# A change to a kernel

A Trainium2 kernel in Tile. Each change is traced through the code before it is run; then its result is given, and at the end why.

## The inputs

From the reference program:

~~~python
D_MODEL = 1024
BATCH = 1
SEQ = 512
DEPTH = 1
CTX_LEN = 256
GRID_W = 64
N_HEADS = 16
N_KV_HEADS = 4
GROUP = N_HEADS // N_KV_HEADS
HEAD_DIM = D_MODEL // N_HEADS
ATTN_WIDTH = N_HEADS * HEAD_DIM
KV_WIDTH = N_KV_HEADS * HEAD_DIM
WINDOW = 128
Q_BLOCK = 128
ROPE_BASE = 10000.0
CONV_WIDTH = D_MODEL
CONV_SIZE = 3
N_EXPERTS = 16
EXPERT_FF = D_MODEL
CAPACITY_FACTOR = 2
N_MOD = 6
IN_WIDTH = ATTN_WIDTH + 2 * KV_WIDTH + 3 * CONV_WIDTH + 2 * D_MODEL
EPS = 1e-6
NEG_INF = -1e30
CHUNK = 64
EXPAND = 2
E_A = EXPAND * D_MODEL // 2
E_B = EXPAND * D_MODEL // 2
A_GROUPS = 8
A_BLOCK = 128
B_GROUPS = 8
CONV_WIDTH_2 = 31
PLE_DIM = 256
NORM_EPS = 1e-6
LN_EPS = 1e-5
N_IN = 3 * E_A + 3 * E_B + 2 * D_MODEL
SPLIT_IDX = [E_A, 2 * E_A, 3 * E_A, 3 * E_A + E_B, 3 * E_A + 2 * E_B,
             3 * E_A + 3 * E_B, 3 * E_A + 3 * E_B + D_MODEL]
_drawn_inputs = setup_inputs
def setup_inputs(seed=0):
    out = dict(first_inputs(seed))
    for name, value in second_inputs(seed + 1).items():
        if name != "x":
            out[name + "_2"] = value
    return out
def setup_inputs(seed=0):
    import zlib
    import numpy as np
    out = dict(_drawn_inputs(seed))
    spreads = {}
    factors = {'ctx': 4.488,
     'b_mod': 2.902,
     'norm1_g': 6.328,
     'attn_sink': 8.0,
     'norm2_g': 28.949,
     'final_norm_g': 2.942,
     'b_in_2': 5.691,
     'a_ln_g_2': 22.746,
     'a_ln_b_2': 56.334,
     'a_bs_2': 8.874,
     'b_conv_b_2': 8.0,
     'b_gn_g_2': 16.178,
     'b_gn_b_2': 43.548,
     'ple_norm_g_2': 38.319,
     'c_ctx': 2.89}
    for name, (base, spread) in spreads.items():
        noise = np.random.default_rng([zlib.crc32(name.encode()), seed]).standard_normal(out[name].shape)
        drawn = base * np.exp(spread * noise) if base else spread * noise
        out[name] = jnp.asarray(drawn.astype(out[name].dtype))
    for name, factor in factors.items():
        out[name] = (out[name] * factor).astype(out[name].dtype)
    return out
~~~

## The kernel

This version passes the check below. Parts that the changes do not touch are left out, as marked.

~~~python
from contextlib import ExitStack
import numpy as np
import concourse.bass as bass
import concourse.tile as tile
from concourse import mybir
from concourse._compat import with_exitstack
F32 = mybir.dt.float32
F32R = mybir.dt.float32r
BF16 = mybir.dt.bfloat16
AF = mybir.ActivationFunctionType
OP = mybir.AluOpType
PSUM = bass.MemoryType.PSUM
T, D, L, HD, NE, CAP = 512, 1024, 256, 64, 16, 64
KT = D // 128
NT = T // 128
NEG = -1e30
def _layout(*parts):
    out, off = {}, 0
    for name, n in parts:
        out[name] = slice(off, off + n)
# ... lines 21 to 23 left out
CL = _layout(("ident", 128), ("sel", 2), ("tok", NT), ("iota", 64),
             ("cos", NT * HD), ("sin", NT * HD), ("mask", 896), ("cmask", 128))
def _constants():
    c = np.zeros((128, CL["total"]), np.float32)
    p = np.arange(128)
    c[:, CL["ident"]] = np.eye(128, dtype=np.float32)
# ... lines 30 to 36 left out
    ang = np.concatenate([ar, ar, ac, ac], -1)
    sgn = np.where((np.arange(64) % 32) < 16, np.float32(-1), np.float32(1))
    c[:, CL["cos"]] = np.cos(ang).reshape(NT, 128, 64).transpose(1, 0, 2).reshape(128, -1)
    c[:, CL["sin"]] = (np.sin(ang) * sgn).reshape(NT, 128, 64).transpose(1, 0, 2).reshape(128, -1)
    q, k = p[:, None], p[None, :]
    prev = np.where(k >= q, 0.0, NEG).astype(np.float32)
    nxt = np.where(k <= q, 0.0, NEG).astype(np.float32)
    z = np.zeros((128, 128), np.float32)
    z2 = np.zeros((128, 256), np.float32)
    c[:, CL["mask"]] = np.concatenate([z2, prev, z, nxt, z2], 1)
    c[:, CL["cmask"]] = ((q // 64) >= (k // 64))
    c[:, CL["iota"]] = np.arange(1, 65)[None]
    return c
@with_exitstack
def tile_two_blocks(ctx: ExitStack, tc: tile.TileContext, a, out):
    nc = tc.nc
    ACT, DVE, PE, POOL, SP = nc.scalar, nc.vector, nc.tensor, nc.gpsimd, nc.sync
    ctx.enter_context(tc.manual_schedule())
    cp = ctx.enter_context(tc.tile_pool(name="cp", bufs=1))
    bp = ctx.enter_context(tc.tile_pool(name="bp", bufs=11))
    wp = ctx.enter_context(tc.tile_pool(name="wp", bufs=2))
    dp = ctx.enter_context(tc.tile_pool(name="dp", bufs=1, space=bass.MemoryType.DRAM))
    def big(name, shape, dt=F32):
        return bp.tile([128] + shape, dt, name=name, tag="B")
    def flat(name):
        v = a[name]
        if len(v.shape) > 1:
            names = " ".join(f"d{i}" for i in range(len(v.shape)))
            v = v.rearrange(f"{names} -> ({names})")
        return v
    def rows(name):
        v = flat(name)
        return v.rearrange("(r p) -> r p", p=128), v.shape[0] // 128
    def brow(name, off, n):
        return bass.AP(tensor=a[name].tensor, offset=a[name].offset + off, ap=[[0, 128], [1, n]])
    kvp = ExitStack()
# ... lines 73 to 80 stand in the diff
        return cur["ps"].tile([128, 1024], F32, name=name, tag="s2", bufs=1)
    nc0 = CL["cos"].start
    cst = cp.tile([128, nc0], F32, name="cst")
    ACT.dma_start(out=cst, in_=a["consts"][:, 0:nc0])
    def C(name):
        s = CL[name]
        return cst[:, s] if s.stop <= nc0 else cst2[:, s.start - nc0:s.stop - nc0]
    ident = C("ident")
    vc = ep.tile([16, 128], F32, name="vc", tag="vc", bufs=1)
    x_d = a["x"][0].rearrange("(t p) d -> p t d", p=128)
    xb = [big(f"x{i}", [2, D]) for i in range(2)]
    cb = big("ctx", [2, D])
    SP.dma_start(out=xb[0], in_=x_d[:, 0:2])
    for i, n in enumerate(("c", "c_ctx")):
        SP.dma_start(out=vc[8 * i:8 * i + 8], in_=rows(n)[0])
    SP.dma_start(out=xb[1], in_=x_d[:, 2:4])
    groups = [["norm1_g", "b_mod", "conv_w", "norm2_g", "b_conv_b_2", "b_gn_g_2", "b_gn_b_2",
               "final_norm_g", "norm_g_2"],
              ["b_in_2", "a_ln_g_2", "a_ln_b_2"]]
    col, used = {}, []
    vt_ = big("vrows", [4, 128])
    vt = [vt_[:, i] for i in range(4)]
    loads = []
    for gi, g in enumerate(groups):
        r = 0
        for n in g:
            v, k = rows(n)
            loads.append((vt[gi][r:r + k], v))
            col[n] = (gi, r)
            r += k
        used.append(r)
    cw_rows, _ = rows("b_conv_w_2")
    c1 = 128 - used[1]
    loads += [(vt[1][used[1]:128], cw_rows[0:c1]), (vt[2], cw_rows[c1:c1 + 128]),
              (vt[3][0:248 - 128 - c1], cw_rows[c1 + 128:248])]
    for d_, v in loads[:2]:
        ACT.dma_start(out=d_, in_=v)
# ... lines 118 to 124 left out
    cols = [cp.tile([128, 128], F32, name=f"cols{gi}") for gi in range(4)]
    def column(name, i, n=1):
        gi, r = col[name]
        return cols[gi][:, r + i:r + i + n]
    def ctap(tap, ct):
        r = tap * 8 + ct
        gi, r = (1, used[1] + r) if r < c1 else ((2, r - c1) if r < c1 + 128 else (3, r - c1 - 128))
        return cols[gi][:, r:r + 1]
# ... lines 133 to 143 left out
    def rstd(dst, src, n, eps):
        DVE.tensor_scalar(dst, src, 1.0 / n, eps, op0=OP.mult, op1=OP.add)
        power(dst)
    zer = ep.tile([1, 512], BF16, name="zer", tag="zer", bufs=1)
    DVE.memset(zer, 0.0)
    def warm(n):
        p_ = bank()
# ... lines 151 to 154 left out
    class Weights:
# ... lines 156 to 159 left out
        def load(self, upto):
            while self.nd <= min(upto, len(self.specs) - 1):
                w, c0 = self.specs[self.nd][:2]
# ... lines 163 to 165 left out
                SP.dma_start(out=raw, in_=w[:, c0:c0 + n].rearrange("(k p) n -> p k n", p=128))
                self.raw[self.nd] = raw
                self.nd += 1
        def begin(self):
# ... lines 170 to 179 left out
            if kind in self.allocs:
                hi, lo = self.allocs[kind](sh)
            else:
                hi = wp.tile([128] + sh, F32R, name="wh", tag="wh")
                lo = wp.tile([128] + sh, F32R, name="wl", tag="wl")
            self.parts[i] = (hi, lo)
            self.load(i + 2)
            return raw, hi, lo
        def steps(self, i, n=4, lo_engine=None):
# ... lines 189 to 191 left out
            def step(j, second):
                if not st:
                    st.extend(self.begin())
                raw, hi, lo = st
                k = raw.shape[1] // n
                ks = slice(k * j, k * j + k)
                if second:
                    (lo_engine or DVE).tensor_tensor(lo[:, ks], raw[:, ks], hi[:, ks].bitcast(F32), op=OP.subtract)
                else:
                    ACT.activation(hi[:, ks], raw[:, ks], AF.Copy)
            return [lambda j=j: step(j // 2, j % 2) for j in range(2 * n)]
        def split(self, upto):
            while self.ns <= min(upto, len(self.specs) - 1):
                for f in self.steps(self.ns):
# ... lines 206 to 214 left out
    class Split:
# ... lines 216 to 221 left out
        def hi(self, k, s=slice(None)):
            return self.h[k // self.per][:, k % self.per, s]
        def lo(self, k, s=slice(None)):
            return self.l[k // self.per][:, k % self.per, s]
        def put(self, k, src, s=slice(None)):
            ACT.activation(self.hi(k, s), src, AF.Copy)
            DVE.tensor_sub(self.lo(k, s), src, self.hi(k, s).bitcast(F32))
    def mm3(ps, ah, al, bh, bl, first, last):
        PE.matmul(ps, ah, bh, start=first, stop=False)
        PE.matmul(ps, ah, bl, start=False, stop=False)
        PE.matmul(ps, al, bh, start=False, stop=last)
    def gemm_ct(ps, w, m, xs, nk=KT):
        wh, wl = w
        ms = slice(m * 128, m * 128 + 128)
        for k in range(nk):
            mm3(ps, wh[:, k, ms], wl[:, k, ms], xs.hi(k), xs.lo(k), k == 0, k == nk - 1)
            yield
    def gemm_tc(ps, w, t, xs, nk=KT):
        wh, wl = w
        ts = slice(t * 128, t * 128 + 128)
        for k in range(nk):
            mm3(ps, xs.hi(k, ts), xs.lo(k, ts), wh[:, k], wl[:, k], k == 0, k == nk - 1)
# ... lines 244 to 248 left out
    class Filler:
        def __init__(self):
            self.q, self.late, self.acc, self.steps = [], [], 0.0, 0
        def add(self, gen):
            self.q.append(gen)
        def defer(self, steps, fn):
            self.late.append([steps, fn])
# ... lines 256 to 262 left out
        def fill(self, n):
            while n > 0 and self.q:
                try:
                    next(self.q[0])
                    n -= 1
                    self.steps -= 1
# ... lines 269 to 271 left out
        def share(self):
            self.acc += self.steps / self.shares if self.steps > 0 else 0
# ... lines 274 to 285 left out
    F = Filler()
    p_ = bank()
    PE.transpose(p_[:, :16], vc, ident[:16, :16])
# ... lines 289 to 293 left out
    def put_cols(gi, n=128):
        p_ = bank()
        PE.transpose(p_[:, :n], vt[gi][:n], ident[:n, :n])
        ACT.activation(cols[gi][:, :n], p_[:, :n], AF.Copy)
    def mod_rows(w, pool, bufs=2):
        p_ = bank("pb", (256,))
        for k in range(KT):
            j = k % 4
            PE.matmul(p_[32 * j:32 * j + 32], sT[:, k, :], w[:, k], start=(k < 4), stop=(k >= 4),
                      tile_position=(0, 32 * j))
        mr = pool.tile([128, 256], F32, name="mr", tag="mr", bufs=bufs)
        ACT.activation(mr, p_, AF.Copy)
        return mr
    def mod_cols(n, mr):
        p_ = bank("pb", (256,))
        c = 2 * n
        for j in range(2):
            PE.matmul(p_[:, 2 * j:2 * j + 2], mr[:, j * 128:j * 128 + 128], C("sel"), start=True, stop=True)
# ... lines 312 to 316 left out
    ct_ = ep.tile([128, 8, 256], F32, name="ctxT", tag="ctxT", bufs=1)
    def src6(t):
        return xb[t // 2][:, t % 2] if t < 4 else cb[:, t - 4]
    def unit(t0, between=lambda: None):
        ACT.activation(ct_[:, 0:4].rearrange("p a b -> p (a b)"), src6(t0), AF.Square, accum_out=ss[:, t0:t0 + 1])
        DVE.tensor_tensor_reduce(ct_[:, 4:8].rearrange("p a b -> p (a b)"), src6(t0 + 1), src6(t0 + 1), 1.0, 0.0,
                                 op0=OP.mult, op1=OP.add, accum_out=ss[:, t0 + 1:t0 + 2])
        rstd(rs[:, t0:t0 + 2], ss[:, t0:t0 + 2], D, 1e-6)
        between()
        DVE.tensor_scalar(src6(t0), src6(t0), rs[:, t0:t0 + 1], None, op0=OP.mult)
        ACT.activation(src6(t0 + 1), src6(t0 + 1), AF.Copy, scale=rs[:, t0 + 1:t0 + 2])
# ... lines 328 to 333 left out
    for g in range(4):
        if g < 3:
            specs.append((w_in, 256 * (g + 1)))
        for c in (1536, 3584, 2560):
            specs.append((w_in, c + 256 * g))
            if len(mods) > 8:
                specs.append(mods.pop(0))
    for j in range(4):
        for p_ in ((w_in, 4608 + 256 * j), (w_pa1, 256 * j), (w_in, 5632 + 256 * j), (w_pc1, 256 * j)):
            specs.append(p_)
            if j in (1, 2):
                specs.append(mods.pop(0))
# ... lines 346 to 360 left out
    DVE.tensor_copy(identr, ident)
    def xT(k):
        p_ = bank()
        for i in range(4):
            PE.transpose(p_[:, i * 128:i * 128 + 128], src6(i)[:, k * 128:k * 128 + 128], ident)
        if k % 2 or k > 3:
            ACT.activation(xt[k // 4][:, k % 4], p_, AF.Copy)
        else:
            DVE.tensor_copy(xt[k // 4][:, k % 4], p_)
    def cT(k):
        p_ = bank("pb", (2, 256))
        for j in range(2):
            for i in range(2):
                PE.transpose(p_[:, j, i * 128:i * 128 + 128],
                             src6(4 + i)[:, (k + j) * 128:(k + j) * 128 + 128], ident)
        ACT.activation(ct_[:, k:k + 2], p_, AF.Copy)
# ... lines 377 to 379 left out
    def gain1(k0):
        ks = slice(k0, k0 + 2)
        DVE.tensor_scalar(ga1[:, ks], modc[:, 8 + k0:10 + k0, :], 1.0, None, op0=OP.add)
        DVE.tensor_mul(ga1[:, ks], ga1[:, ks], column("norm1_g", k0, 2)[:, :, None].to_broadcast([128, 2, 2]))
    full = ep.tile([128, 2, 512], F32, name="full", tag="full", bufs=1)
    nfull = [0]
    def modulated(dst, t_, k, i):
        sc, sh = ga1[:, k, i:i + 1], modc[:, k, i:i + 1]
        l = full[:, nfull[0] % 2, 0:t_.shape[-1]]
        nfull[0] += 1
        ACT.activation(dst.hi(k), t_, AF.Identity, bias=sh, scale=sc)
        DVE.tensor_scalar(l, t_, sc, sh, op0=OP.mult, op1=OP.add)
        DVE.tensor_sub(dst.lo(k), l, dst.hi(k).bitcast(F32))
    kvc = bank2("kvc")
    def open_sums(banks):
        for p_ in banks:
            PE.matmul(p_, zer[:, 0:128], zer, start=True, stop=False)
        return banks
    def kv_mm(acc, w, k, parts=(2, 0, 1)):
        for z, wz in ((0, 0), (0, 1), (1, 0)):
            for part in parts:
                t0, src = ((0, hx), (2, hx), (0, hc))[part]
                for j in range(2):
                    ts = slice((t0 + j) * 128, (t0 + j) * 128 + 128)
                    PE.matmul(acc[part][:, 256 * j:256 * j + 256], (src.lo if z else src.hi)(k, ts), w[wz][:, k],
# ... lines 405 to 416 left out
    m0 = mod_rows(mws[0], ep)
# ... lines 418 to 421 left out
    mod_cols(0, m0)
# ... lines 423 to 425 left out
    st = W.steps(0)
# ... lines 427 to 443 left out
    m0 = mod_rows(mws[1], ep)
# ... lines 445 to 447 left out
    mod_cols(1, m0)
# ... lines 449 to 454 left out
    st1 = W.steps(1)
    unit(4, lambda: [st1.pop(0)() for _ in range(4)])
    for d_, v in loads[2:]:
        POOL.dma_start(out=d_, in_=v)
# ... lines 459 to 466 left out
    m0 = mod_rows(mws[2], ep)
    m1 = mod_rows(mws[6], ep)
    kvs(vacc, wv, 1, (0, 1))
    mod_cols(2, m0)
# ... lines 471 to 478 left out
    m0 = mod_rows(mws[3], ep)
    m1 = mod_rows(mws[7], ep)
    kvs(kacc, wk, 2, (0, 1, 2))
    mod_cols(3, m0)
# ... lines 483 to 488 left out
    pe_.close()
    kv = kvp.enter_context(tc.tile_pool(name="kv", bufs=1, reuse_waits="tile"))
    sp = pa.enter_context(tc.tile_pool(name="spA", bufs=2, reuse_waits="tile"))
    def rope(ps, t0):
        r = sp.tile([128, 2, 4, 64], F32, name="rope", tag="rope", bufs=1)
        s = sp.tile([128, 2, 4, 64], F32, name="ropes", tag="ropes", bufs=1)
        pv = ps.rearrange("p t (h d) -> p t h d", d=64)
        cs = C("cos").rearrange("p (t d) -> p t d", d=64)[:, t0:t0 + 2, None, :].to_broadcast([128, 2, 4, 64])
        DVE.tensor_mul(r, pv, cs)
        sn = C("sin").rearrange("p (t h z f) -> p t h z f", h=2, z=2, f=16)
        p5 = ps.rearrange("p t (q h z f) -> p t q h z f", h=2, z=2, f=16)
# ... lines 500 to 506 left out
    kT = [kv.tile([128, 2, 768], F32R, name=f"kT{g}", tag=f"kT{g}") for g in range(4)]
    V = kv.tile([128, 6, 256], F32, name="V", tag="V")
    def k_post(part):
# ... lines 510 to 514 left out
        ACT.activation(s8[:, :, 0], k8, AF.Copy)
        DVE.tensor_sub(s8[:, :, 1], k8, s8[:, :, 0].bitcast(F32))
        return kst
    def k_T(part, kst):
        for g in range(4):
# ... lines 520 to 523 left out
            dst = kT[g][:, :, part * 256:part * 256 + 256].rearrange("p z (j q) -> p z j q", j=2)
            ACT.activation(dst, p_.bitcast(F32), AF.Copy)
# ... lines 526 to 531 left out
    W.split(2)
    kst[1] = k_post(1)
    kvs(vacc, wv, 3, (0, 1, 2))
    kst[2] = k_post(2)
    for part in range(3):
        ACT.activation(V[:, 2 * part:2 * part + 2, :], vacc[part], AF.Copy)
    W.load(3)
    sink8 = cp.tile([128, 16], F32, name="sink8")
    DVE.tensor_scalar(sink8, sink, 8.0, None, op0=OP.mult)
    oT = [big(f"oT{i}", [4, 512]) for i in range(2)]
    yT = [big(f"yT{i}", [4, 512]) for i in range(2)]
    qTs = {}
    qdone = [-1]
    lead = [5]
    def ahead(nxt, step):
        if nxt and step >= lead[0]:
            nxt.pop(0)()
    def q_group(g):
        i, w = nextw()
        nxt = W.steps(i + 1)
        qT = big("qT", [4, 512], F32R)
        qTs[g] = qT
        def q_T(tp, qst):
            for hp in range(2):
                p_ = bank("pT", (2, 2, 128), F32R)
                for hh in range(2):
                    for j in range(2):
                        PE.transpose(p_[:, hh, j, :], qst[:, j, 2 * hp + hh].rearrange("p a d -> p (a d)"), identr)
                dst = qT[:, 2 * hp:2 * hp + 2, tp * 256:tp * 256 + 256].rearrange("p i (j q) -> p i j q", j=2)
                ACT.activation(dst, p_.bitcast(F32), AF.Copy)
            if tp:
                qdone[0] = g
        for tp in range(2):
            pq = bank("pq", (2, 256))
            for j in range(2):
                for s, _ in enumerate(gemm_tc(pq[:, j], w, 2 * tp + j, hx)):
                    ahead(nxt, 8 * tp + 4 * j + s)
# ... lines 569 to 576 stand in the diff
        nxt = W.steps(i + 1)
        hooks = hooks or {}
        for m in range(2):
            p_ = bank()
            for s, _ in enumerate(gemm_ct(p_, w, m, xs)):
                ahead(nxt, 8 * m + s)
                for h in hooks.get(8 * m + s, ()):
                    h()
                yield
            post(m, p_)
    WIDE = [(t, h) for h in range(2) for t in range(NT)]
    DEEP = [(0, 0), (1, 0), (0, 1), (1, 1), (2, 0), (2, 1), (3, 0), (3, 1)]
    def tc512(xs, post, order, hooks=None, cut=False, split=True):
        ws, ps = {}, {}
        hooks = hooks or {}
        nxt = []
        for u, (t, h) in enumerate(order):
            if h not in ws:
                i, ws[h] = nextw()
                assert not nxt
                nxt = W.steps(i + 1) if split or not h else []
            pieces = 2 if cut and t == NT - 1 else 1
            if t not in ps:
                ps[t] = [bank() for c in range(pieces)]
            ts = slice(t * 128, t * 128 + 128)
            for c in range(pieces):
                cs = slice(c * 256, c * 256 + 256) if pieces > 1 else slice(0, 512)
                p_ = ps[t][c][:, 0:cs.stop - cs.start]
                for kk in range(4):
                    k = 4 * h + kk
                    mm3(p_, xs.hi(k, ts), xs.lo(k, ts), ws[h][0][:, kk, cs], ws[h][1][:, kk, cs], k == 0,
                        k == KT - 1)
                    if not c:
                        if nxt and (order is WIDE or u > 0 or kk):
                            r = 2 if order is DEEP and 1 not in ws else 1
                            for f in nxt[:r]:
                                f()
                            nxt = nxt[r:]
                        for f in hooks.get(4 * u + kk, ()):
# ... lines 616 to 618 left out
    def mod_hooks(h, dst, add, after):
        w = []
        def step(k):
            if not w:
                w.append(nextw()[1])
            sc = sT[:, 4 * h + k, 0:1]
            if h or k or add:
                DVE.scalar_tensor_tensor(dst, w[0][:, k], sc, dst, op0=OP.mult, op1=OP.add)
            else:
                DVE.tensor_scalar(dst, w[0][:, k], sc, None, op0=OP.mult)
# ... lines 629 to 631 left out
        return hooks
    bmp = cp.tile([128, 32], F32, name="bmp")
    for i, (n, o) in enumerate((("b_mod", 3072), ("b_mod", 4096), ("norm2_g", 0))):
        v_ = bass.AP(tensor=a[n].tensor, offset=a[n].offset + o, ap=[[2, 128], [256, 4], [1, 2]])
        POOL.dma_start(out=bmp[:, 8 * i:8 * i + 8].rearrange("p (q k) -> p q k", k=2), in_=v_)
    def mod_columns(c, acc_):
        p_ = bank("pb", (4,))
        for j in range(4):
            cs = slice(256 * (j // 2) + j % 2, 256 * (j // 2) + 256, 2)
            PE.matmul(p_[:, j:j + 1], acc_[:, cs], onec, start=True, stop=True)
        DVE.tensor_add(modd[:, c - 24:c - 20], p_, bmp[:, c - 24:c - 20])
    def conv_posts(j):
        zt = []
        def post_u(m, p_):
            if not m:
                zt.append(sp.tile([128, 2, 514], F32, name="zs", tag="zs", bufs=1))
                DVE.memset(zt[0][:, :, 0:1], 0.0)
                DVE.memset(zt[0][:, :, 513:514], 0.0)
            zs = zt[0]
            ACT.activation(zs[:, m, 1:513], p_, AF.Copy)
        def post_c(m, p_):
            zs = zt[0]
            ct = 2 * j + m
            y = yT[ct // 4][:, ct % 4]
            DVE.tensor_mul(zs[:, m, 1:513], p_, zs[:, m, 1:513])
            DVE.tensor_scalar(y, zs[:, m, 0:512], column("conv_w", ct), None, op0=OP.mult)
            for tap in (1, 2):
                DVE.scalar_tensor_tensor(y, zs[:, m, tap:tap + 512], column("conv_w", 8 * tap + ct), y,
                                         op0=OP.mult, op1=OP.add)
        def post_b(m, p_):
            y = yT[(2 * j + m) // 4][:, (2 * j + m) % 4]
            DVE.tensor_mul(y, p_, y)
        return post_u, post_c, post_b
    class Block:
        def __init__(self, g, b):
            self.g, self.b = g, b
# ... lines 668 to 701 stand in the diff
            DVE.tensor_add(e4, sink[:, 4 * g:4 * g + 4], self.m4)
            ACT.activation(e4, e4, AF.Exp)
            DVE.tensor_add(sm, sm, e4)
            DVE.reciprocal(sm, sm)
            for i in range(4):
                DVE.tensor_scalar(self.P[i][:, :self.n], self.P[i][:, :self.n], sm[:, i:i + 1], None, op0=OP.mult)
# ... lines 708 to 714 stand in the diff
            if not kk:
                self.po = bank("po", (2, 128))
            g, vi = self.g, self.keys[kk]
            for h in range(2):
                PE.matmul(self.po[64 * h:64 * h + 64], V[:, vi, g * 64:g * 64 + 64], self.pt[kk][:, :, h, :],
                          start=(kk == 0), stop=(kk == self.nk - 1), tile_position=(0, 64 * h))
            if kk == self.nk - 1:
                ACT.activation(oT[g // 2][:, 2 * (g % 2):2 * (g % 2) + 2, self.b * 128:self.b * 128 + 128], self.po,
                               AF.Copy)
        def values(self, c):
            if c % 2:
                return
            for kk in (c - 2, c - 1):
                if kk >= 0:
                    self.value(kk)
            for kk in (c, c + 1):
                if kk < self.nk:
                    self.turn(kk)
        def late(self):
            if self.nk == 5:
                self.value(4)
    def order():
        n = 0
        for g in range(4):
            if g < 3:
                yield q_group(g + 1)
            for post in conv_posts(g):
                hooks = {}
                if n < 8:
                    if n % 2 == 0:
                        macc = sp.tile([128, 512], F32, name="macc", tag="macc", bufs=1)
                    hooks = mod_hooks(n % 2, macc, False, lambda c=24 + 2 * (n - 1), m=macc: mod_columns(c, m))
# ... lines 747 to 752 stand in the diff
    F.run(q_group(0))
    for it in todo:
        F.add(it)
    blocks = [Block(g, b) for g in range(4) for b in range(4)] + [None]
    older = old = None
    F.steps, F.shares = 16 * len(todo), 10 * len(blocks)
    for n, new in enumerate(blocks):
        if new:
# ... lines 761 to 768 stand in the diff
            if not i and older:
                older.late()
            if old:
                old.values(i)
            F.share()
        older, old = old, new
    if older:
        older.late()
    F.drain()
    F.flush()
    pa.close()
    kvp.close()
    gp = ctx.enter_context(tc.tile_pool(name="gp", bufs=1, reuse_waits="tile"))
    pq2 = ExitStack()
    bp2 = pq2.enter_context(tc.tile_pool(name="bp2", bufs=7, reuse_waits="tile"))
    tp = pq2.enter_context(tc.tile_pool(name="tp", bufs=4, reuse_waits="tile"))
    pb = ExitStack()
    cur["ps"] = pb.enter_context(tc.tile_pool(name="psB", bufs=8, space=PSUM, reuse_waits="tile"))
    def big2(name, shape, dt=F32):
        return bp2.tile([128] + shape, dt, name=name, tag="B2")
    def tmp(name="t", shape=(512,), dt=F32):
        return tp.tile([128] + list(shape), dt, name=name, tag="t")
    one = gp.tile([128, 128], F32, name="one")
    DVE.memset(one, 1.0)
    def gate_start(tag, off):
        g_ = gp.tile([128, D], F32, name=tag, tag=tag)
        DVE.memset(g_, 0.0)
        ACT.dma_start(out=g_[0:1], in_=bass.AP(tensor=a["b_mod"].tensor, offset=a["b_mod"].offset + off,
                                               ap=[[0, 1], [1, D]]))
        return g_
    def gate_row(dst):
        p_ = bank()
        PE.matmul(p_, one, dst, start=True, stop=True)
        ACT.activation(dst, p_, AF.Copy)
    os_ = Split("os", 512, big2)
    ys_ = Split("ys", 512)
    mg_ = []
    def bigm(name, shape, dt):
        mg_.append(0)
# ... lines 808 to 819 left out
    def eload(tags):
        for tag in tags.split():
            i = len(etiles)
            if i < len(elist) and not (tag == "wr" and i >= len(elist) - 14):
                w, k, nc_ = elist[i]
                if tag == "X":
# ... lines 826 to 829 left out
                    etiles.append((t_, tag))
# ... lines 831 to 835 left out
                etiles.append(([t_[:, j] for j in range(k)], tag))
# ... lines 837 to 865 left out
    def xrow(t, s=slice(None)):
        return xr[t // 2][:, t % 2, s]
    def half(n):
        return slice(n * 512, n * 512 + 512)
    def dcol(k):
        return slice(256 * (k // 2) + k % 2, 256 * (k // 2) + 256, 2)
    ga2 = cp.tile([128, 8], F32, name="ga2")
    DVE.tensor_scalar(ga2, modd[:, 8:16], 1.0, None, op0=OP.add)
# ... lines 874 to 876 left out
    def router_prep():
        p_ = bank("pb", (16,))
        for k in range(KT):
            PE.matmul(p_, sh2[:, k:k + 1].to_broadcast([128, 128]), wr_[:, k], start=(k == 0), stop=(k == KT - 1))
        DVE.tensor_scalar(rb, p_, -1.0, None, op0=OP.mult)
        DVE.scalar_tensor_tensor(wr_, wr_, -1.0, ga2[:, :, None].to_broadcast([128, KT, 16]), op0=OP.mult, op1=OP.mult)
    aff = gp.tile([128, NT, 32], F32, name="aff")
    DVE.memset(aff, 0.0)
    DVE.tensor_copy(aff[:, :, 16], C("tok"))
# ... lines 886 to 897 left out
    DVE.tensor_scalar(tri, C("mask")[:, 256:384], 0.0, None, op0=OP.is_equal)
    DVE.memset(ones, 1.0)
    def small(name, n):
        return cp.tile([128, n], F32, name=name, tag=name, bufs=2)
# ... lines 902 to 905 left out
    def half_T(t, n):
        p_ = bank("pT", (4, 128))
        for i in range(4):
            PE.transpose(p_[:, i], xrow(t, dcol(4 * n + i)), ident)
        xTs[t] = tmp("xT", (4, 128))
        late = n and t == NT - 1
        for sq in (late, not late):
            if sq:
                ACT.activation(tops, xrow(t, half(n)), AF.Square, accum_out=sq1[:, t, n:n + 1])
            else:
                ACT.activation(xTs[t], p_, AF.Copy)
# ... lines 917 to 930 left out
    def logit(t):
        l = lg[:, t]
        DVE.tensor_add(l, l, pls[t])
        DVE.scalar_tensor_tensor(l, l, s1(t), rb, op0=OP.mult, op1=OP.add)
        mxs[t] = mx = small("mx", 2)
        DVE.tensor_reduce(mx[:, 0:1], l, axis=mybir.AxisListType.X, op=OP.min)
        ACT.activation(l, l, AF.Exp, bias=mx[:, 0:1], scale=-1.0, accum_out=mx[:, 1:2])
    def soft(t):
        sm = mxs[t][:, 1:2]
        DVE.reciprocal(sm, sm)
        DVE.tensor_scalar(aff[:, t, :16], lg[:, t], sm, None, op0=OP.mult)
# ... lines 942 to 949 left out
    def pw_T():
        for k in range(2):
            p_ = bank("pT", (NT, 128))
            for t in range(NT):
                PE.transpose(p_[:, t], pw["p"][:, 0, t * 256 + k * 128:t * 256 + k * 128 + 128], ident)
            ACT.activation(pw["p"][:, 1, k * 512:k * 512 + 512], p_.rearrange("p a b -> p (a b)"), AF.Copy)
    def pw_tile(i):
        t, n = i // 2, i % 2
        p_ = bank("pw")
# ... lines 959 to 962 left out
        if t == 3:
            o = tops if n else affT
            ACT.activation(o, p_, AF.Copy)
            POOL.dma_start(out=pw_d[:, t, half(n)], in_=o)
        else:
            o = pw["p"][:, 0] if t == 2 else xe[:, t].rearrange("p k c -> p (k c)")
            ACT.activation(o[:, half(n)], p_, AF.Copy)
# ... lines 970 to 972 left out
    sums = {}
    def out_quarter(u, n, h, hooks):
        i, w = nextw()
        nxt = W.steps(i + 1) if u < 3 else []
        for t in range(NT):
            ts = slice(t * 128, t * 128 + 128)
            if not h:
                sums[n, t] = bank()
            for kk in range(4):
                k = 4 * h + kk
                mm3(sums[n, t], mg.hi(k, ts), mg.lo(k, ts), w[0][:, kk], w[1][:, kk], k == 0, k == KT - 1)
# ... lines 984 to 986 left out
                for f in hooks.get(16 * u + 4 * t + kk, ()):
# ... lines 988 to 1018 left out
    PE.transpose(pt, aff.rearrange("p t c -> p (t c)"), ident)
    run(gpw)
    pb.close()
    pc = ExitStack()
    psC = pc.enter_context(tc.tile_pool(name="psC", bufs=2, space=PSUM, reuse_waits="tile"))
    cur["ps"] = psC
    def bank3(name):
        return psC.tile([128, 2, 512], F32, name=name, tag="s2", bufs=3)
# ... lines 1027 to 1030 left out
        DVE.max(out=m8, in_=a0)
# ... lines 1032 to 1052 left out
    PE.transpose(rt[:, 0, 0:16], thr.to_broadcast([16, 128]), ident[:16, :16])
# ... lines 1054 to 1057 left out
    PE.matmul(cnt, tri, ge, start=True, stop=False)
# ... lines 1059 to 1063 left out
    DVE.tensor_tensor(pp, ge, cnt, op=OP.mult)
    post = gp.tile([128, NT, 32], F32, name="post", tag="post")
    DVE.tensor_tensor(post[:, :, 0:16], pp[:, :, 0:16], pp[:, :, 16:32], op=OP.add)
# ... lines 1067 to 1070 left out
    def onehot(p):
        Gu[p] = tmp("Gu", (NT, 128))
        DVE.tensor_tensor(Gu[p].rearrange("p t (e s) -> p t e s", e=2),
                          C("iota")[:, None, None, :].to_broadcast([128, NT, 2, 64]),
# ... lines 1075 to 1079 left out
    def gather(*ks):
        for k in ks:
# ... lines 1082 to 1084 left out
            ACT.activation(xe[:, 0, k], p_, AF.Identity, bias=sh2[:, k:k + 1], scale=ga2[:, k:k + 1])
# ... lines 1086 to 1088 left out
    def gates(p):
        p_ = bank("pg", (18,))
# ... lines 1091 to 1095 left out
        for e in range(2):
            es = slice(64 * e, 64 * e + 64)
            DVE.tensor_copy(gt_[es, p:p + 1], p_[es, 2 * p + e:2 * p + e + 1])
        if p:
# ... lines 1100 to 1102 left out
            ACT.activation(r, r, AF.Copy, scale=sl[:, p:p + 1])
    def slots(p, n):
        r = xe[:, p % 2].rearrange("p k c -> p (k c)")
        p_ = bank("pg", (4, 128))
        for i in range(4):
            PE.transpose(p_[:, i], r[:, dcol(4 * n + i)], ident)
        for i in range(4):
            k = 4 * n + i
            DVE.tensor_scalar(xe[:, p % 2, k], p_[:, i], ga2[:, k:k + 1], sh2[:, k:k + 1], op0=OP.mult, op1=OP.add)
    GT = []
    def slots_T(p):
        if not p:
            GT.append(big2("GT", [4, 512], F32R))
        p_ = bank("pg", (512,))
        for t in range(NT):
            PE.transpose(p_[:, t * 128:t * 128 + 128], Gu[p][:, t], ident)
        ACT.activation(GT[0][:, p % 4], p_, AF.Copy)
    def pair_gemm(ps, i0, lhs, side=()):
        for q in range(4):
# ... lines 1122 to 1124 left out
            for kk in range(2):
                k = 2 * q + kk
                for n in range(2):
                    for e in range(2):
                        PE.matmul(ps[64 * e:64 * e + 64, n], lhs(k, e), tiles[e][kk][:, n * 512:n * 512 + 512],
                                  start=(k == 0), stop=(k == KT - 1), tile_position=(0, 64 * e))
# ... lines 1131 to 1135 left out
        p_ = bank("pg")
# ... lines 1137 to 1147 left out
    def put_y(p, py, ns=(0, 1)):
        yt = {}
        for n in ns:
            yt[n] = tmp("yt")
            DVE.scalar_tensor_tensor(yt[n], py[n] if type(py) is list else py[:, n], gt_[:, p:p + 1], g2b[:, half(n)], op0=OP.mult, op1=OP.mult)
            ACT.activation(ybuf[p][:, 0, half(n)], yt[n], AF.Copy)
# ... lines 1154 to 1158 left out
    def xrow2(t, s=slice(None)):
        return xf[t // 2][:, t % 2, s]
    def x2_half(t, n, tile_):
        combine_half(7, t, n)
        DVE.tensor_mul(xrow2(t, half(n)), xrow(t, half(n)), fng[:, half(n)])
        for i, row in enumerate((xrow, xrow2)):
            ACT.activation(tile_("sqx"), row(t, half(n)), AF.Square, scale=D ** -0.5,
                           accum_out=sq4[:, t, n, i:i + 1])
# ... lines 1167 to 1185 left out
    for p in range(8):
# ... lines 1187 to 1205 left out
        for n in range(2):
            p_ = bank("pg", (4, 128))
            for i in range(4):
                PE.transpose(p_[:, i], hb[:, 0, dcol(4 * n + i)], ident)
            d_ = hb[:, 1, n * 512:n * 512 + 512].rearrange("p (a b) -> p a b", b=128)
            if n:
                DVE.tensor_copy(d_, p_)
            else:
                ACT.activation(d_, p_, AF.Copy)
# ... lines 1215 to 1224 left out
        py = bank3("py")
# ... lines 1226 to 1234 left out
        py = [py[:, 0], bank3("py1")[:, 0]]
# ... lines 1236 to 1238 left out
        DVE.tensor_scalar(strip, ident, 0.0, None, op0=OP.mult)
        for z in range(2):
            DVE.tensor_scalar(strip[:, 31 + 32 * z:32 + 32 * z], ident[:, 0:1], 0.0, 1.0 / 128, op0=OP.mult, op1=OP.add)
        DVE.tensor_add(rsel, ident[0:64, 0:8], ident[0:64, 32:40])
        DVE.tensor_scalar(cmat, ident, -1.0 / 128, None, op0=OP.add)
        ybuf[p] = big("yb", [2, D], F32R)
        for n in range(2):
            for q, (k0, nk) in enumerate(lasts[n]):
# ... lines 1247 to 1254 left out
                for k in range(k0, k0 + nk):
                    for e in range(2):
                        PE.matmul(py[n][64 * e:64 * e + 64], hlhs(k, e), tiles[e][k - k0], start=(k == 0),
                                  stop=(k == KT - 1), tile_position=(0, 64 * e))
            if n:
                ylast = hb[:, 0, half(1)]
                DVE.scalar_tensor_tensor(ylast, py[1], gt_[:, p:p + 1], g2b[:, half(1)], op0=OP.mult, op1=OP.mult)
            else:
                put_y(p, py, [n])
    pc.close()
    pq2.close()
    cv = ctx.enter_context(tc.tile_pool(name="cv", bufs=9, reuse_waits="tile"))
    bp3 = ctx.enter_context(tc.tile_pool(name="bp3", bufs=4, reuse_waits="tile"))
    tq = ctx.enter_context(tc.tile_pool(name="tq", bufs=3, reuse_waits="tile"))
    cur["ps"] = ctx.enter_context(tc.tile_pool(name="psD", bufs=8, space=PSUM, reuse_waits="tile"))
# ... lines 1270 to 1277 left out
    def v_chunk(j):
        i, w = nextw()
        nxt = W.steps(i + 1)
        for tp_ in range(2):
# ... lines 1282 to 1286 left out
            d_ = v[tp_][:, :, 256 * j:256 * j + 256]
            DVE.tensor_add(d_, p_, bvb[:, 256 * j:256 * j + 256][:, None, :].to_broadcast([128, 2, 256]))
            ACT.activation(d_, d_, AF.Gelu_apprx_tanh)
# ... lines 1290 to 1293 left out
    def x2_stats(t):
        DVE.scalar_tensor_tensor(ae[:, t, 0:1], sq4[:, t, 0, 0:1], 1e-6, sq4[:, t, 1, 0:1], op0=OP.add, op1=OP.add)
        DVE.tensor_add(ae[:, t, 1:2], sq4[:, t, 0, 1:2], sq4[:, t, 1, 1:2])
        DVE.scalar_tensor_tensor(ae[:, t, 1:2], ae[:, t, 0:1], 1e-6, ae[:, t, 1:2], op0=OP.mult, op1=OP.add)
        power(ae[:, t])
    def x2_diag(t):
        DVE.tensor_scalar(dg[:, t], ident, ae[:, t, 1:2], None, op0=OP.mult)
    def xf_row(t):
        ACT.activation(xrow2(t), xrow2(t), AF.Copy, scale=ae[:, t, 0:1])
    w0 = W.steps(0)
# ... lines 1304 to 1307 left out
    def h2_T(t, k):
        if not t:
            hT[k] = bank("hT", (NT, 128))
        PE.matmul(hT[k][:, t], xrow2(t, slice(k * 128, k * 128 + 128)), dg[:, t], start=True, stop=True)
    def h2_put(k):
        p_ = hT.pop(k).rearrange("p a b -> p (a b)")
        g_ = column("norm_g_2", k)
        ACT.activation(h2.hi(k), p_, AF.Copy, scale=g_)
        DVE.scalar_tensor_tensor(h2.lo(k), p_, g_, h2.hi(k).bitcast(F32), op0=OP.mult, op1=OP.subtract)
# ... lines 1317 to 1338 left out
    def first_chunk(post):
        i, (wh, wl) = 0, W.parts[0]
        ci[0] = 1
        ps = [bank() for m in range(2)]
        nxt = W.steps(1)
        for k in range(KT):
            if k == 6:
                W.parts.pop(0)
            for z, (w_, x_) in enumerate(((wh, h2.hi), (wl, h2.hi), (wh, h2.lo))):
                for m in range(2):
                    PE.matmul(ps[m], w_[:, k, m * 128:m * 128 + 128], x_(k), start=(k == 0 and z == 0),
# ... lines 1350 to 1360 left out
        for m in range(2):
            post(m, ps[m])
# ... lines 1363 to 1372 left out
    def spatial_T(n):
        p_ = bank("pT", (4, 128))
        for g in range(4):
            PE.transpose(p_[:, g], wsb[:, 0, 4 * n + g], ident)
        ACT.activation(wsT[:, 0, 4 * n:4 * n + 4], p_, AF.Copy)
    def spatial_bias(n):
        p2 = bank("pT", (4, 128))
        PE.matmul(p2, one, wsT[:, 0, 4 * n:4 * n + 4], start=True, stop=True)
        for g in range(4):
            DVE.scalar_tensor_tensor(wsT[:, 1, 4 * n + g], p2[:, g], column("a_ln_b_2", 4 * n + g),
                                     wsb[:, 1, 4 * n + g], op0=OP.mult, op1=OP.add)
# ... lines 1384 to 1400 left out
    cin, co = {}, {}
    gsp = gp.tile([128, 2, 512], F32R, name="gsp", tag="g2b")
    def gn_split(src):
        ACT.activation(gsp[:, 0], src, AF.Copy)
        POOL.tensor_tensor(gsp[:, 1], src, gsp[:, 0].bitcast(F32), op=OP.subtract)
    def conv_tap(ct, k):
        def f():
            if k == 0:
                co[ct] = cv.tile([128, 512], F32, name="co", tag="cv")
                DVE.tensor_scalar(co[ct], cin[ct][:, 0:512], ctap(0, ct), column("b_conv_b_2", ct), op0=OP.mult,
                                  op1=OP.add)
            else:
                DVE.scalar_tensor_tensor(co[ct], cin[ct][:, k:k + 512], ctap(k, ct), co[ct], op0=OP.mult, op1=OP.add)
        return f
    def gn_center(ct):
        p_ = bank()
# ... lines 1417 to 1420 left out
        ACT.activation(co[ct], p_, AF.Copy)
# ... lines 1422 to 1427 left out
    def gn_steps(ct):
        return [lambda: gn_split(co[ct]), lambda: gn_center(ct), lambda: gn_split(sqs.pop(ct)), lambda: gn_var(ct)]
    def conv_bg(ct):
        gn = dict(zip((2, 7, 11, 16), gn_steps(ct - 1))) if ct else {}
        for k in range(31):
            BG.append([conv_tap(ct, k), gn.get(k)])
    for j in range(4):
        sg = {}
        def post_g(m, p_):
            sg[m] = tm("sg")
            ACT.activation(sg[m], p_, AF.Sigmoid, bias=column("b_in_2", (AG0 // 128) + 2 * j + m))
        def post_ab(m, p_):
# ... lines 1440 to 1442 left out
            DVE.scalar_tensor_tensor(cin[ct][:, 30:542], p_, column("b_in_2", (AB0 // 128) + ct), sg[m], op0=OP.add,
                                     op1=OP.mult)
# ... lines 1445 to 1459 left out
    def v_shift():
        DVE.scalar_tensor_tensor(vr[:, 1], mv[:, :, 0], -1.0, vr[:, 0], op0=OP.mult, op1=OP.mult)
    def v_norm(t):
        r = v[t // 2][:, t % 2]
        ACT.activation(r, r, AF.Identity, bias=vr[:, 1, t:t + 1], scale=vr[:, 0, t:t + 1])
# ... lines 1465 to 1475 left out
    for j in range(4):
        def post_u(m, p_):
            ct = 2 * j + m
            ACT.activation(ug[:, ct % 4], p_, AF.Gelu_apprx_tanh, bias=column("b_in_2", ct))
        def mixed(m):
# ... lines 1481 to 1487 left out
            DVE.scalar_tensor_tensor(tv, pm, column("a_ln_g_2", ct),
                                     wsT[:, 1, ct][:, None, :].to_broadcast([128, 4, 128]), op0=OP.mult, op1=OP.add)
            DVE.tensor_mul(u_, u_, t_)
        def post_z(m, p_):
            ct = 2 * j + m
            t_ = tm()
            ACT.activation(t_, p_, AF.Silu, bias=column("b_in_2", (ZA0 // 128) + ct))
# ... lines 1495 to 1499 left out
    for j in range(4):
        def post_ga(m, p_):
            ct = 2 * j + m
            ACT.activation(ma[ct // 4][:, ct % 4], p_, AF.Sigmoid, bias=column("b_in_2", (GA0 // 128) + ct))
# ... lines 1504 to 1509 left out
    for j in range(4):
        def post_gb(m, p_):
            ct = 2 * j + m
            ACT.activation(gb[ct // 4][:, ct % 4], p_, AF.Sigmoid, bias=column("b_in_2", (GB0 // 128) + ct))
# ... lines 1514 to 1516 left out
    def gn_rstd():
        rv = tm("rv")[0:64]
        DVE.tensor_scalar(rv, pvar[:64], 1e-5, None, op0=OP.add)
        ACT.activation(rv, rv, AF.Sqrt)
        DVE.reciprocal(rv, rv)
        ACT.activation(rvs, rv, AF.Copy)
# ... lines 1523 to 1527 left out
    for j in range(4):
        def hn(m):
# ... lines 1530 to 1532 left out
            DVE.tensor_mul(co[ct], pr, co[ct])
            ACT.activation(co[ct], co[ct], AF.Silu, bias=column("b_gn_b_2", ct), scale=column("b_gn_g_2", ct))
        def post_zb(m, p_):
            ct = 2 * j + m
            t_ = tm()
            ACT.activation(t_, p_, AF.Silu, bias=column("b_in_2", (ZB0 // 128) + ct))
            DVE.tensor_mul(t_, t_, co[ct])
# ... lines 1540 to 1559 left out
    def norm3(t):
        r = rr[:, t:t + 1]
        DVE.scalar_tensor_tensor(r, sq2[:, t, 0:1], 1e-6, sq2[:, t, 1:2], op0=OP.add, op1=OP.add)
        power(r)
        x3r[t] = [cv.tile([128, 512], F32, name="x3r", tag="cv") for _ in range(2)]
        for n in range(2):
            DVE.scalar_tensor_tensor(x3r[t][n], xrow2(t, half(n)), r, plg[:, half(n)], op0=OP.mult, op1=OP.mult)
    def put_x3(t):
        ts = slice(t * 128, t * 128 + 128)
        for n in range(2):
            p_ = bank("pT", (4, 128))
            for i in range(4):
                PE.transpose(p_[:, i], x3r[t][n][:, i * 128:i * 128 + 128], ident)
            ACT.activation(x4.h[n][:, :, ts], p_, AF.Copy)
            DVE.tensor_sub(x4.l[n][:, :, ts], p_, x4.h[n][:, :, ts].bitcast(F32))
    def post_x3(n, t, cs, p_):
        DVE.tensor_add(xrow2(t, half(n)), p_, xrow2(t, half(n)))
        ACT.activation(tm("jk"), xrow2(t, half(n)), AF.Square, scale=D ** -0.5, accum_out=sq2[:, t, n:n + 1])
# ... lines 1578 to 1593 left out
    def square_x4(t, cs, i):
        ACT.activation(tm("jk")[:, 0:cs.stop - cs.start], xrow2(t, cs), AF.Square, scale=D ** -0.5,
                       accum_out=sq3[:, t, i:i + 1])
    def finish(t):
        r = rr[:, t:t + 1]
        DVE.scalar_tensor_tensor(r, sq3[:, t, 0:1], 1e-6, sq3[:, t, 1:2], op0=OP.add, op1=OP.add)
# ... lines 1600 to 1602 left out
        DVE.scalar_tensor_tensor(xrow2(t, half(1)), xrow2(t, half(1)), r, fgb[:, half(1)], op0=OP.mult, op1=OP.mult)
        SP.dma_start(out=out_d[:, t, half(1)], in_=xrow2(t, half(1)))
        ACT.activation(xrow2(t, half(0)), xrow2(t, half(0)), AF.Copy, scale=r)
# ... lines 1606 to 1611 left out
    def post_x4b(t, cs, p_):
        cs = slice(512 + cs.start, 512 + cs.stop)
# ... lines 1614 to 1619 left out
        elif cs.stop < D:
            finish(t - 1)
            add_x4(t, cs, t_)
        else:
            square_x4(t, slice(512, 768), 1)
# ... lines 1625 to 1647 left out
~~~

## The check

Each version is built for the chip and then run in the instruction-level simulator with its race detector on. The run must end, and the outputs must be finite and agree with the reference within bounds. A version can fail by a data race, a semaphore race, a deadlock, NaN or inf, wrong values, a read of memory that it has not written, or a refusal by the build. The simulator fills memory that was never written with NaN and refuses most reads of bytes that still belong to an earlier tile. Tile gives a tile its slot at its first write; tiles of one tag take their slots in the order in which the code first writes them, while other ready work may be reordered; a deadlock over slots is found when the kernel is built. The race detector takes semaphore waits and drains, with what follows from them, as order. Queue order serves between TensorE's matmuls and transposes, except in the row-tile case below; on another engine it does not order a compute instruction's write after an earlier compute instruction's read, whatever the distance. It also counts as data races, when nothing orders them, two engines on one PSUM bank and 32-partition quadrant, reads included; two matmuls from different row tiles of one tiling mode into one bank and quadrant; and two Pool instructions in which different Q7 cores both read or both write the same 16 partitions, the cores being counted from each operand's start partition. A wait on an engine's compute instruction covers its earlier compute instructions. Most reads of SBUF or PSUM bytes last written under another tensor's name are refused, padding included.

## Change 1, to the kernel above

~~~diff
--- before.py
+++ after.py
@@ -73,8 +73,8 @@
     pe_ = ExitStack()
     ep = pe_.enter_context(tc.tile_pool(name="ep", bufs=6))
     pa = ExitStack()
-    psA = pa.enter_context(tc.tile_pool(name="psA", bufs=6, space=PSUM))
-    cur = {"ps": psA}
+    pz = ExitStack()
+    cur = {"ps": pz.enter_context(tc.tile_pool(name="psA", bufs=6, space=PSUM, reuse_waits="tile"))}
     def bank(name="pb", shape=(512,), dt=F32):
         return cur["ps"].tile([128] + list(shape), dt, name=name, tag="b")
     def bank2(name="s2"):
@@ -569,8 +569,10 @@
                     yield
             qr = rope(pq, 2 * tp)
             qst = sp.tile([128, 2, 4, 2, 64], F32R, name="qst", tag="qst", bufs=1)
-            ACT.activation(qst[:, :, :, 0, :], qr, AF.Copy)
-            F.defer(2, lambda qst=qst, qr=qr: DVE.tensor_sub(qst[:, :, :, 1, :], qr, qst[:, :, :, 0, :].bitcast(F32)))
+            q4 = qst.rearrange("p j (u i) a d -> p (j u) (i a) d", i=2)
+            q2 = qr.rearrange("p j (u i) d -> p (j u) i d", i=2)
+            ACT.activation(q4[:, :, 0::3], q2, AF.Copy)
+            F.defer(2, lambda q4=q4, q2=q2: DVE.tensor_sub(q4[:, :, 1:3], q2, q4[:, :, 0::3].bitcast(F32)))
             F.defer(9, lambda tp=tp, qst=qst: q_T(tp, qst))
     def ct_chunk(xs, post, hooks=None):
         i, w = nextw()
@@ -668,34 +670,47 @@
             self.kb = kb = [t for t in (b - 1, b, b + 1) if 0 <= t < NT]
             self.nl = nl = len(kb) * 128
             self.n = n = nl + 256
-            if b == NT - 1:
-                self.lo, self.co, self.s0, self.mask = 256, 0, 0, C("mask")[:, 0:512]
-                self.keys = [4, 5] + kb
+            self.full = len(kb) == 3
+            if self.full:
+                self.cols = [(128, 512, 128, 256), (1024, 768, 768, 0)]
+            elif not b:
+                self.cols = [(0, 256, 0, 384), (1024, 1280, 1024, 384)]
             else:
-                self.lo, self.co, self.s0 = 512 - nl, 512, 512 - nl
-                self.mask = C("mask")[:, 896 - n:]
-                self.keys = kb + [4, 5]
+                self.cols = [(256, 0, 0, 0), (1280, 1024, 1024, 0)]
+            self.keys = [4, 5] + kb if b == NT - 1 else kb + [4, 5]
             self.P, self.pt, self.nk = [], {}, n // 128
-        def scores(self, i):
-            g, kb, nl, n, lo, co = self.g, self.kb, self.nl, self.n, self.lo, self.co
-            if not i:
+        def scores(self, u):
+            g, kb, nl, n = self.g, self.kb, self.nl, self.n
+            if not u:
                 self.m4 = sp.tile([128, 4], F32, name="m4", tag="m4")
                 self.sm = sp.tile([128, 4], F32, name="sm", tag="sm")
             m4, sm = self.m4, self.sm
-            s2 = bank2()
-            q = qTs[g][:, i, self.b * 128:self.b * 128 + 128]
-            for z in range(2):
-                PE.matmul(s2[:, lo:lo + nl], q, kT[g][:, z, kb[0] * 128:kb[0] * 128 + nl], start=(z == 0),
-                          stop=(z == 1))
-            for z in range(2):
-                PE.matmul(s2[:, co:co + 256], q, kT[g][:, z, 512:768], start=(z == 0), stop=(z == 1))
-            p_ = sp.tile([128, 640], F32, name="P", tag="P", bufs=8)
-            self.P.append(p_)
-            DVE.tensor_tensor_reduce(p_[:, :n], s2[:, self.s0:self.s0 + n], self.mask, 1.0,
-                                     sink8[:, 4 * g + i:4 * g + i + 1], op0=OP.add, op1=OP.max,
-                                     accum_out=m4[:, i:i + 1])
-            DVE.tensor_scalar(m4[:, i:i + 1], m4[:, i:i + 1], -0.125, None, op0=OP.mult)
-            ACT.activation(p_[:, :n], p_[:, :n], AF.Exp, bias=m4[:, i:i + 1], scale=0.125, accum_out=sm[:, i:i + 1])
+            s3 = cur["ps"].tile([128, 1536], F32, name="s3", tag="s3", bufs=1)
+            ks = (slice(kb[0] * 128, kb[0] * 128 + nl), slice(512, 768))
+            def product(i, c, z):
+                q = qTs[g][:, 2 * u + i, self.b * 128:self.b * 128 + 128]
+                c0, k_ = self.cols[i][c], ks[c]
+                d_ = s3[:, c0:c0 + k_.stop - k_.start]
+                if z and tiled:
+                    r = slice(64 * i, 64 * i + 64)
+                    PE.matmul(d_, q[r], kT[g][r, 1, k_], start=False, stop=True, tile_position=(64 * i, 0))
+                else:
+                    PE.matmul(d_, q, kT[g][:, z, k_], start=(z == 0), stop=(z == 1))
+            for c in range(2):
+                tiled = not c or not self.full
+                for i, z in ((0, 0), (1, 0), (0, 1), (1, 1)) if tiled else ((0, 0), (0, 1), (1, 0), (1, 1)):
+                    product(i, c, z)
+            for i in range(2):
+                h = 2 * u + i
+                s0, m0 = self.cols[i][2:]
+                p_ = sp.tile([128, 640], F32, name="P", tag="P", bufs=8)
+                self.P.append(p_)
+                DVE.tensor_tensor_reduce(p_[:, :n], s3[:, s0:s0 + n], C("mask")[:, m0:m0 + n], 1.0,
+                                         sink8[:, 4 * g + h:4 * g + h + 1], op0=OP.add, op1=OP.max,
+                                         accum_out=m4[:, h:h + 1])
+                DVE.tensor_scalar(m4[:, h:h + 1], m4[:, h:h + 1], -0.125, None, op0=OP.mult)
+                ACT.activation(p_[:, :n], p_[:, :n], AF.Exp, bias=m4[:, h:h + 1], scale=0.125,
+                               accum_out=sm[:, h:h + 1])
         def normalize(self):
             g, sm = self.g, self.sm
             e4 = sp.tile([128, 4], F32, name="e4", tag="e4")
@@ -708,7 +723,8 @@
         def turn(self, kk):
             p_ = bank("pT", (4, 128))
             for i in range(4):
-                PE.transpose(p_[:, i, :], self.P[i][:, kk * 128:kk * 128 + 128], ident)
+                c = (kk + 2) % 5 if self.full and i % 2 else kk
+                PE.transpose(p_[:, i, :], self.P[i][:, c * 128:c * 128 + 128], ident)
             self.pt[kk] = sp.tile([128, 2, 2, 128], F32, name="PT", tag="PT", bufs=4)
             ACT.activation(self.pt[kk], p_.rearrange("p (i h) q -> p i h q", h=2), AF.Copy)
         def value(self, kk):
@@ -747,6 +763,8 @@
                 yield ct_chunk(hx, post, hooks)
                 n += 1
     todo = list(order())
+    pz.close()
+    cur["ps"] = pa.enter_context(tc.tile_pool(name="psQ", bufs=5, space=PSUM, reuse_waits="tile"))
     F.defer(6, lambda: k_T(0, kst[0]))
     F.defer(13, lambda: k_T(1, kst[1]))
     F.defer(20, lambda: k_T(2, kst[2]))
@@ -761,8 +779,8 @@
             while qdone[0] < new.g:
                 F.fill(1)
         for i in range(5):
-            if new and i < 4:
-                new.scores(i)
+            if new and i in (0, 2):
+                new.scores(i // 2)
             F.share()
             if new and i == 3:
                 new.normalize()
~~~

### Trace

1. Hunks in order.
- psA moves into its own stack `pz` and gains `reuse_waits="tile"`; tags `b` (6 slots) and `s2`.
- `q_group`: `qst` is written through views `q4`, `q2`; head pairs are packed differently.
- `Block.__init__`: `cols` and `full` replace `lo/co/s0/mask`.
- `scores(u)`: two heads per call in a new PSUM tile `s3` [128,1536], tag `s3`, bufs=1; row-tiled second passes.
- `turn`: the column index `c` is rotated for odd heads of full blocks.
- psA is closed and psQ (bufs=5) is opened before the attention loop.
- `scores` is called at i = 0 and 2.

2. PSUM space. psA: 6 banks of `b` plus 2 for `s2` = 8. psQ: 5 of `b` plus `s3` (1536 fp32 = 6 KiB = 3 banks) = 8. `bank2` had its loop use in `scores`, now removed, and `kvc` is taken earlier. The total fits once psA is closed.

3. Does `pz.close()` come too early? `todo = list(order())` creates generators; `q_group` and `ct_chunk` contain `yield`, so their `bank()` calls run later, under psQ. `vacc` is copied out by `ACT.activation(V[:, 2 * part:...], vacc[part], AF.Copy)` before the close. The deferred `k_T(part, kst[...])` takes `kst`, which `k_post` writes with ACT and DVE and returns. The lines allocating `kst` and the `k_T` bank are left out. No printed line touches a psA tile after the close.

4. Slots of tag `b`, now 5. `po` lives from `value(0)` at i=2 until `late()` at i=0 of the next n; the next `po` is first written at i=2 of that n, so one is live. A filler holds one open sum (`p_` or `pq`). `pT` in `turn` and `q_T` and `pb` in `mod_columns` are read out by the instruction traced directly after their writes. At most three or four slots are held, and no reader depends on a later allocation. `s3` at u=1 waits for the two DVE reduces of u=0, which are traced earlier. No cycle forms.

5. Packing of `qst`. `q4` has shape [128, 4, 4, 64], with index (i a) in 0..3. `0::3` gives slots 0 and 3, so hi of head i=0 goes to (0,0) and hi of i=1 to (1,1). `1:3` gives lo of i=0 at (0,1) and lo of i=1 at (1,0); the subtrahend `q4[:, :, 0::3]` pairs by i. All four slots are written. After the transpose in `q_T`, even heads hold hi on partitions 0-63 and lo on 64-127; odd heads hold lo on 0-63 and hi on 64-127. The merges (j u) and (i a) have strides 512/256 and 128/64, so both collapse.

6. Arithmetic of the tiled pass. For z=1, `r = slice(64 * i, 64 * i + 64)` picks partitions 0-63 for i=0 and 64-127 for i=1, which is hi in both cases by step 5. The product is qh·kT[r, 1]. The old code multiplied the full [hi; lo] by `kT[:, z]`, which gives the full product only when each z plane holds the same part on both halves. The transposes in `k_T` are left out. With that layout z=0 gives (qh+ql)·kh in either packing, and the tiled pass drops only ql·kl, the term `mm3` also omits. `tile_position=(64 * i, 0)` matches the operands' start partition, as the Trainium skill's "TensorE: Matmul & The Clock Gate" requires.

7. Banks and written-bits. The Trainium skill's "PSUM — Partial Sum Buffer" states that a first matmul clears the bits of its whole bank, and that different row tiles must not write one bank together. Banks: 0 = columns 0-511, 1 = 512-1023, 2 = 1024-1535.
- Full (b=1,2; nl=384). c=0, tiled: i0 writes 128-511 (bank 0), i1 writes 1024-1407 (bank 2). The starts and the row tiles fall in different banks. c=1, untiled: i0 writes 512-767 at z0 then z1, then i1 writes 768-1023. The start of i1 clears bank 1 after the group of i0 has ended, and the data stays.
- b=0 (nl=256). c=0: i0 0-255, i1 1024-1279. c=1: i0 256-511, i1 1280-1535. Bank 0 sees only row tile 0 and bank 2 only row tile 64. The c=1 starts follow the finished c=0 groups.
- b=3. c=0: i0 256-511, i1 1280-1535; c=1: i0 0-255, i1 1024-1279. The same separation holds.
Each output lies inside one bank.

8. Row tiles across calls. Does a bank get row tile 0 in one call and 64 in the next? i0 always uses bank 0 and i1 bank 2; bank 1 takes only full-array matmuls. A tiled z=1 follows a full-array z=0 on its bank, which is a different tiling mode, so queue order serves. Between calls the new `s3` waits on the DVE reads of the old one.

9. Reads of `s3` against writes. Full, n=640: i0 reads 128-767 and i1 reads 768-1407. b=0 and b=3, n=512: i0 reads 0-511 and i1 reads 1024-1535. Each range is written in the same call by step 7; columns 0-127 and 1408-1535 of a full block are never read. Only DVE reads `s3`, after all eight matmuls are traced; both heads share bank 1 on that one engine, and the PE writes precede them as tracked dependencies.

10. Masks. Layout: z2 0-255, prev 256-383, z 384-511, nxt 512-639, z2 640-895.
- Full i0: scores are local(3) then ctx; mask 256-895 = prev, z, nxt, z2, matching.
- Full i1: scores are ctx (768-1023) then local (1024-1407); mask 0-639 = z2, prev, z, nxt, matching.
- b=0: local tiles 0,1 then ctx; mask 384-895 = z, nxt, z2.
- b=3: ctx then tiles 2,3; mask 0-511 = z2, prev, z.
All four agree with the key order, and 895 is the last column of the mask.

11. `turn`. For a full block `keys = kb + [4, 5]`. An odd head's P is ctx0, ctx1, l0, l1, l2. `c = (kk + 2) % 5` gives kk=0→2, 1→3, 2→4, 3→0, 4→1, that is l0, l1, l2, ctx0, ctx1, equal to `keys`. `self.P` is appended in order h = 0..3, so `i % 2` is the pair index. Non-full blocks have one order for both heads, and c = kk.

12. Loop order and P slots. `scores(0)` at i=0 and `scores(1)` at i=2 both precede `normalize` at i=3, so all four columns of `m4` and `sm` are written. Tag `P` has 8 slots: block n takes the slots of block n-2, whose last `turn` was traced in `values(4)` of iteration n-1 at the latest. `late()` reads `pt`, not `P`. `m4` and `sm` (2 slots) of n-2 were last read in its `normalize`. For these three tags, each slot's release is traced before its next first write.

13. Weighing. No fault follows from the printed lines. The riskiest new access is the pair of row-tiled matmuls issued back to back; `self.cols` closes it by keeping i=0 in bank 0 and i=1 in bank 2, and `tiled = not c or not self.full` keeps the shared bank 1 untiled and sequential. Remaining doubt lies in the left-out layout of `kT`, the half-height float32r matmul and the handover from psA to psQ. The forecast is a pass.

Verdict before the run: it passes the check (chance of passing: 80 in 100).

### Result

The version passed the check. It also gave the right result on a Trainium2 chip.

## Why change 1 passed

A near version failed with a data race:

~~~text
PsumBankConflict: PSUM bank conflict (core 0): PE WRITE(s3_1304) and the earlier PE WRITE(s3_1304) both use PSUM bank 6, partitions 0-31, and nothing orders them: the earlier instruction is PE instruction #768 and engine PE is only synchronized with PE instructions through #726. PSUM collision: two Tensor Engine matmuls from different row tiles (stationary operands at SBUF partitions 0 and 64, tiling mode 64x128) write the same PSUM bank quadrant (partitions 0-127 and 0-127) without ordering. The PE array runs different row tiles of one tiling mode concurrently; on trn2 this is NRT error 1004 (PSUM_COLLISION) at 4 or more fp32 columns per matmul and silently wrong sums at 1-2 columns.
[cut]
~~~

From that version to this one:

~~~diff
--- before.py
+++ after.py
@@ -692,15 +692,13 @@
                 c0, k_ = self.cols[i][c], ks[c]
                 d_ = s3[:, c0:c0 + k_.stop - k_.start]
-                if z:
+                if z and tiled:
                     r = slice(64 * i, 64 * i + 64)
                     PE.matmul(d_, q[r], kT[g][r, 1, k_], start=False, stop=True, tile_position=(64 * i, 0))
                 else:
-                    PE.matmul(d_, q, kT[g][:, 0, k_], start=True, stop=False)
-            if self.full:
-                steps = ((0, 0, 0), (0, 1, 0), (1, 0, 0), (0, 1, 1), (1, 0, 1), (1, 1, 0), (0, 0, 1), (1, 1, 1))
-            else:
-                steps = [(i, c, z) for c in range(2) for z in range(2) for i in range(2)]
-            for st_ in steps:
-                product(*st_)
+                    PE.matmul(d_, q, kT[g][:, z, k_], start=(z == 0), stop=(z == 1))
+            for c in range(2):
+                tiled = not c or not self.full
+                for i, z in ((0, 0), (1, 0), (0, 1), (1, 1)) if tiled else ((0, 0), (0, 1), (1, 0), (1, 1)):
+                    product(i, c, z)
             for i in range(2):
                 h = 2 * u + i
~~~

The weak place is the middle bank of `s3`. In a full block both context products land there: head i=0 at columns 512-767 and head i=1 at 768-1023, from `self.cols = [(128, 512, 128, 256), (1024, 768, 768, 0)]`. The deciding rule stands in the message and in the Trainium skill's "PSUM — Partial Sum Buffer", which agree: matmuls from different row tiles of one tiling mode must not write one bank and quadrant unordered, and queue order does not separate them.

The near version's `if z:` tiled every second pass. Its full-block steps `(0, 1, 1)` and `(1, 1, 1)` therefore wrote the middle bank from stationary partitions 0 and 64. The message names `s3_1304`, PSUM bank 6 and those two partitions but no columns, so this is likely the pair: it is the only bank of `s3` that both heads write. Putting other products between the two did not count as order.

Here `tiled = not c or not self.full` with `if z and tiled:` makes those two passes full-array matmuls. Row tile 0 then writes only the first bank and row tile 64 only the third. The order `(0, 0), (0, 1), (1, 0), (1, 1)` also ends head 0's group before head 1's start clears the bank's written-bits. The chip run gave the right result.

The trace in hindsight. One clause of step 6 is false: the old code gives the full product not only when each z plane of `kT` holds the same part on both halves, since planes holding [kh; kl] and [kl; kh] would sum to it as well, and with those the tiled pass would drop ql·kh for even heads. Step 7 decided it, placing each product in its bank and noting that c=1 of a full block is untiled and sequential; step 13 named `tiled = not c or not self.full` as the closing line. Step 8 added that the middle bank takes only full-array matmuls.

Steps 3 and 6 rested on left-out lines (the `kst` allocation, the `k_T` transposes); step 6 assumed each z plane of `kT` holds the same part on both halves. Step 4's count of held slots was an estimate. The right values in the simulator and on the chip bear out, within the check's bounds, the `kT` layout, the half-height float32r matmul and the handover from psA to psQ for these inputs.

To carry over. When a change adds row-tiled matmuls (`tile_position` with different row starts) into a multi-bank PSUM tile, map every output's columns to its bank for each branch and check that no bank and quadrant receives two row tiles of one tiling mode without a wait or an explicit drain between them. Where two groups share a bank and quadrant, check also that one ends before the other's start.
